# A change to a kernel

A Trainium2 kernel in Tile. Each change is traced through the code before it is run; then its result is given, and at the end why.

## The inputs

From the reference program:

~~~python
D_MODEL = 1024
BATCH = 1
SEQ = 512
DEPTH = 1
ATTN_HEADS = D_MODEL // 256
ATTN_HEAD_DIM = 64
ATTN_V_DIM = 2 * ATTN_HEAD_DIM
ATTN_QK_WIDTH = ATTN_HEADS * 2 * ATTN_HEAD_DIM
ATTN_V_WIDTH = ATTN_HEADS * ATTN_V_DIM
Q_BLOCK = 128
NEG_INF = -1e30
REL_BUCKETS = 32
REL_MAX_DISTANCE = 128
SSM_GROUP_CH = 16
SSM_WIDTH = D_MODEL // 2
SSM_GROUPS = SSM_WIDTH // SSM_GROUP_CH
SSM_STATE = 64
SSM_DT_MIN = 1e-3
SSM_DT_MAX = 1e-1
SSM_EIG_MAX_RE = -1e-4
N_BRANCHES = 2
SPLIT_Q = ATTN_QK_WIDTH
SPLIT_K = SPLIT_Q + ATTN_QK_WIDTH
SPLIT_V = SPLIT_K + ATTN_V_WIDTH
SPLIT_U = SPLIT_V + SSM_WIDTH
IN_WIDTH = SPLIT_U + N_BRANCHES * D_MODEL
MOE_GROUPS = 4
MOE_EXPERTS_PER_GROUP = 8
MOE_EXPERTS = MOE_GROUPS * MOE_EXPERTS_PER_GROUP
MOE_TOP_K = 2
MOE_D_FF = D_MODEL // 2
MOE_BLOCK = 256
NORM_EPS = 1e-6
SUBLN_EPS = 1e-5
kernel_name = 'hybrid_diffattn_s5_hiermoe_block'
~~~

## The kernel

This version passes the check below. Parts that the changes do not touch are left out, as marked.

~~~python
import math
from contextlib import ExitStack
import concourse.bass as bass
import concourse.tile as tile
from concourse import mybir
from concourse._compat import with_exitstack
F32 = mybir.dt.float32
F32R = mybir.dt.float32r
BF16 = mybir.dt.bfloat16
I32 = mybir.dt.int32
AF = mybir.ActivationFunctionType
OP = mybir.AluOpType
AX = mybir.AxisListType
PSUM = bass.MemoryType.PSUM
DRAM = bass.MemoryType.DRAM
T, D = 512, 1024
KC = D // 128
NT = T // 128
NE = 32
CAP = 64
H = 4
NST = 16
MAGIC = 12582912.0
TWO_PI = 2.0 * math.pi
# ... lines 25 to 28 left out
LAMBDA_INIT = 0.8 - 0.6 * math.exp(-0.3 * 0)
SUBLN_EPS = 1e-5
LN2_HI = 0.693359375
LN2_LO = math.log(2.0) - LN2_HI
NWS = 4
NWH = 4
RING = 16
FA, FB = 3, 3
COL = {"c": 0, "bada": 8, "g1": 24, "subg": 32, "lre": 33, "lim": 49, "ls": 65, "dsk": 81, "ident": 85, "sel": 213}
NCOL = 217
CST = {"iota": 0, "ustr": 512, "tri": 640, "tri4": 704, "i64": 720, "tok": 784}
NCST = 792
def _ap(t, off, pat):
    a = t[:] if not isinstance(t, bass.AP) else t
    return bass.AP(tensor=a.tensor, offset=a.offset + off, ap=pat)
@with_exitstack
def hybrid_block(ctx: ExitStack, tc: tile.TileContext, x, cols, cst, ada_a, ada_b, b_rows, bc_rows, lamv, relb,
                 onehot, units, rw, rb, bpad, cpad, w_ein, w_eout, out, dbg=None):
    nc = tc.nc
    V, S, G, TE = nc.vector, nc.scalar, nc.gpsimd, nc.tensor
    dbg = dbg or {}
    def dump(name, t):
        if name in dbg:
            nc.sync.dma_start(dbg[name], t)
    per = ctx.enter_context(tc.tile_pool(name="per", bufs=1))
    psum = ctx.enter_context(tc.tile_pool(name="psum", bufs=1, space=PSUM))
    dram = ctx.enter_context(tc.tile_pool(name="dram", bufs=1, space=DRAM))
    def bank(i, shape=(128, 512), name=None):
        return psum.tile(list(shape), F32, tag=f"b{i}", name=name or f"bank{i}")
    p1 = ExitStack()
    late = p1.enter_context(tc.tile_pool(name="late", bufs=1))
    early = p1.enter_context(tc.tile_pool(name="early", bufs=1))
    mid = p1.enter_context(tc.tile_pool(name="mid", bufs=1))
    def t1(tag, shape, dt=F32, name=None):
        pool = late if tag[:-1] == "tmp" else mid if tag[:-1] in ("BT", "CT", "sgA", "xs") else early
        return pool.tile(list(shape), dt, tag=tag, name=name or tag)
    def tt(o, a, b, op, eng=None):
        (eng or V).tensor_tensor(o, a, b, op=op)
    def ts(o, a, s1, op0, s2=None, op1=None, eng=None):
        (eng or V).tensor_scalar(o, a, s1, s2, op0=op0, **({"op1": op1} if op1 is not None else {}))
    def stt(o, a, s, b, op0, op1, **k):
        V.scalar_tensor_tensor(o, a, s, b, op0=op0, op1=op1, **k)
    def f32(a):
        return a.bitcast(F32)
    colt = per.tile([128, NCOL], F32, name="colt")
    nc.sync.dma_start(colt, cols)
    xs = [per.tile([128, D], F32, name=f"X{i}", tag=f"X{i}") for i in range(NT)]
    for i in range(NT):
        nc.sync.dma_start(xs[i], x[i * 128:(i + 1) * 128, :])
    cstt = per.tile([128, NCST], F32, name="cstt")
    ident = colt[:, COL["ident"]:COL["ident"] + 128]
    iota = cstt[:, 0:512]
    i64 = cstt[:, CST["i64"]:CST["i64"] + 64]
    def col(name, n=1, off=0):
        return colt[:, COL[name] + off:COL[name] + off + n]
    def const(name, v, dt=F32, shape=(128, 1)):
        t = per.tile(list(shape), dt, name=name)
        V.memset(t, v)
        return t
    eps6 = const("eps6", 1e-6)
    halfpi = const("halfpi", math.pi / 2)
    NU = 52
    wu, wst, gate1 = {}, {}, []
    def load(u):
        if u not in wst:
            if u < 48:
                wst[u] = late.tile([128, 1024], F32, tag="WS", bufs=NWS, name=f"ws{u}")
            else:
                wst[u] = per.tile([128, 1024], F32, tag=f"HH{u - 48}", name=f"ws{u}")
            nc.sync.dma_start(wst[u], units[u])
    def unit(u):
        if u in wu:
            return wu[u]
        load(u)
        st = wst[u]
        if u >= 44:
            v = st.rearrange("p (k f) -> p k f", k=2)
            tt(v, v, gate1[0][:, None, 512 * (u >= 48):512 * (u >= 48) + 512].to_broadcast([128, 2, 512]), OP.mult, eng=G)
        hi = mid.tile([128, 1024], F32R, tag="WH", bufs=NWH, name=f"wh{u}")
        lo = mid.tile([128, 1024], F32R, tag="WL", bufs=NWH, name=f"wl{u}")
        S.activation(hi, st, AF.Copy)
        tt(lo, st, f32(hi), OP.subtract)
        wu[u] = [(hi[:, 512 * q:512 * q + 512], lo[:, 512 * q:512 * q + 512]) for q in range(2)]
        return wu[u]
    def ahead(u):
        for v in range(u, min(u + 2, NU)):
            unit(v)
    def blk(b, n=1):
        if b % 8 == 0:
            ahead(b // 8)
        hi, lo = unit(b // 8)[(b % 8) // 4]
        o = 128 * (b % 4)
        return hi[:, o:o + 128 * n], lo[:, o:o + 128 * n]
    def mm3(o, w, xx, start, stop, w_first=True):
        wh, wl = w
        xh, xl = xx
        prs = ((wh, xh), (wh, xl), (wl, xh))
        for i, (a, b) in enumerate(prs):
            if not w_first:
                a, b = b, a
            TE.matmul(o, a, b, start=start and i == 0, stop=stop and i == 2)
    def mm3x(o, st, mv, start, stop):
        (sh, sl), (mh, ml) = st, mv
        for i, (a, b) in enumerate(((sh, mh), (sh, ml), (sl, mh))):
            TE.matmul(o, a, b, start=start and i == 0, stop=stop and i == 2)
    cact = early.tile([128, KC], F32, name="cact")
    S.activation(cact, col("c", 8), AF.Silu)
    c32 = early.tile([128, KC, 32], F32, name="c32")
    V.tensor_copy(c32, cact[:, :, None].to_broadcast([128, KC, 32]))
    def sl(t, i):
        return t[:, i]
    def pair(shape=(128, 2, 512), name="pair"):
        return psum.tile(list(shape), F32, tag="b23", name=name)
    def two(i, name):
        if i == 0:
            return [bank(0, name=name), bank(1, name=name)]
        t = pair(name=name)
        return [t[:, 0], t[:, 1]]
    prm = early.tile([128, 32, NST], F32, name="prm")
    names = ("lr", "st", "mag", "ang", "k", "r", "ar", "sn", "cs", "are", "aim", "fh", "fl", "f2h", "f2l", "den", "nr",
             "cor", "coi", "t0", "t1", "mag2", "a2r", "a2i", "er", "ei", "nei")
    P_ = {n: prm[:, i] for i, n in enumerate(names)}
    lre, lim, lst = col("lre", NST), col("lim", NST), col("ls", NST)
    ki = early.tile([128, NST], I32, name="ki")
    def exp_(o, v, k, r):
        ts(r, v, -87.0, OP.max, 88.0, OP.min)
        ts(k, r, 1.0 / math.log(2.0), OP.mult, MAGIC, OP.add)
        ts(k, k, -MAGIC, OP.add)
        stt(r, k, -LN2_HI, r, OP.mult, OP.add)
        stt(r, k, -LN2_LO, r, OP.mult, OP.add)
        ts(o, r, 1.0 / 5040, OP.mult)
        for f in (720, 120, 24, 6, 2, 1):
            stt(o, o, 1.0 / f, r, OP.add, OP.mult)
        ts(ki, k, 127.0, OP.add)
        ts(ki, ki, 23, OP.logical_shift_left)
        stt(o, o, 1.0, ki.bitcast(F32), OP.add, OP.mult)
    def params_a():
        p = P_
        ts(p["lr"], lre, -1e-4, OP.min)
        exp_(p["st"], lst, p["k"], p["t1"])
        tt(p["t0"], p["lr"], p["st"], OP.mult)
        exp_(p["mag"], p["t0"], p["k"], p["t1"])
        tt(p["ang"], lim, p["st"], OP.mult)
    def params_b():
# ... lines 173 to 183 left out
        S.activation(p["sn"], p["r"], AF.Sin)
        S.activation(p["cs"], p["ar"], AF.Sin, bias=halfpi, scale=-1.0)
        tt(p["are"], p["mag"], p["cs"], OP.mult)
        tt(p["aim"], p["mag"], p["sn"], OP.mult)
        tt(p["mag2"], p["mag"], p["mag"], OP.mult)
# ... lines 189 to 195 left out
        ts(p["k"], p["k"], -MAGIC, OP.add)
        stt(p["f2h"], p["fh"], 2.0, p["k"], OP.mult, OP.subtract)
        tt(p["t0"], p["lr"], p["lr"], OP.mult)
        tt(p["t1"], lim, lim, OP.mult)
# ... lines 200 to 207 left out
        tt(p["t1"], p["nr"], lim, OP.mult)
        tt(p["t0"], p["t0"], p["t1"], OP.subtract)
        tt(p["coi"], p["t0"], p["den"], OP.mult)
        tt(p["t0"], p["are"], p["are"], OP.mult)
        tt(p["t1"], p["aim"], p["aim"], OP.mult)
        tt(p["a2r"], p["t0"], p["t1"], OP.subtract)
        stt(p["a2i"], p["are"], 2.0, p["aim"], OP.mult, OP.mult)
    def w32(a):
        return a[:, :, None].to_broadcast([128, NST, 32])
    def v32(a):
        return a.rearrange("p (t h) -> p t h", h=32)
    def rsqrt(o, v, tmp):
        ts(o.bitcast(I32), v.bitcast(I32), -0.5, OP.mult, 1597463007.0, OP.add)
        for _ in range(3):
            stt(tmp, o, -0.5, v, OP.mult, OP.mult)
            tt(tmp, tmp, o, OP.mult)
            stt(o, tmp, 1.5, o, OP.add, OP.mult)
    st4 = per.tile([128, 4, NT], F32, name="st4")
# ... lines 226 to 228 left out
        S.activation(scr, xs[i], AF.Square, accum_out=st4[:, 0, i:i + 1])
# ... lines 230 to 236 left out
    tx = [late.tile([128, 512], F32, tag="mag", bufs=2, name="tx") for i in range(2)]
    BT = [t1(f"BT{i}", [128, 2, 4, 128], name=f"BT{i}") for i in range(2)]
    CT = [t1(f"CT{i}", [128, 2, NST, 32], name=f"CT{i}") for i in range(2)]
    G0 = early.tile([128, 4, 32], F32, name="G0")
    def cmul(o_re, o_im, a_re, a_im, b_re, b_im, tmp):
        tt(o_re, a_re, b_re, OP.mult)
        tt(tmp, a_im, b_im, OP.mult)
        tt(o_re, o_re, tmp, OP.subtract)
        tt(o_im, a_re, b_im, OP.mult)
        tt(tmp, a_im, b_re, OP.mult)
        tt(o_im, o_im, tmp, OP.add)
    def load_bc():
        nc.sync.dma_start(bp, bpad)
        nc.sync.dma_start(CT[0].rearrange("p r t h -> p r (t h)"), cpad)
    def setup_b():
        cmul(v32(bb[0]), v32(bb[1]), w32(P_["cor"]), w32(P_["coi"]), v32(bp[:, 0]), v32(bp[:, 1]), v32(tx[0]))
        cmul(v32(abb[0]), v32(abb[1]), w32(P_["are"]), w32(P_["aim"]), v32(bb[0]), v32(bb[1]), v32(tx[0]))
    def setup_t():
        for i, e in enumerate((bb, abb)):
            for ri in range(2):
                ps = bank(6, name="bt")
                for c in range(4):
                    TE.transpose(ps[:, c * 128:(c + 1) * 128], e[ri][:, c * 128:(c + 1) * 128], ident)
                S.copy(BT[i][:, ri].rearrange("p c s -> p (c s)"), ps)
# ... lines 261 to 274 left out
    def bT(a, c):
        return a[:, 4 * c:4 * c + 4][:, :, None].to_broadcast([128, 4, 128])
    def table(c):
        tmp = t1(f"tmp{c % 2}", [128, 2, 4, 128], name="tabtmp")
        ph, kk = tmp[:, 0], tmp[:, 1]
        ib = iota[:, None, :128].to_broadcast([128, 4, 128])
        cosT[c] = t1(f"cos{c}", [128, 4, 128])
        sinT[c] = t1(f"sin{c}", [128, 4, 128])
        tt(ph, ib, bT(P_["f2h"], c), OP.mult)
        ts(kk, ph, MAGIC, OP.add, -MAGIC, OP.add)
        tt(ph, ph, kk, OP.subtract)
        tt(kk, ib, bT(P_["f2l"], c), OP.mult)
        tt(ph, ph, kk, OP.add)
        ts(kk, ph, MAGIC, OP.add, -MAGIC, OP.add)
        tt(ph, ph, kk, OP.subtract)
        S.activation(sinT[c], ph, AF.Sin, scale=6.283185)
        stt(kk, ph, -1.0, ph, OP.mult, OP.max)
        S.activation(cosT[c], kk, AF.Sin, bias=halfpi, scale=-TWO_PI)
        s4 = slice(4 * c, 4 * c + 4)
        cmul(P_["er"][:, s4], P_["ei"][:, s4], P_["a2r"][:, s4], P_["a2i"][:, s4], cosT[c][:, :, 127], sinT[c][:, :, 127],
             P_["t0"][:, s4])
    hh = [per.tile([128, 2, T], F32R, tag=f"HH{k}", name=f"hh{k}") for k in range(4)]
    hl = [per.tile([128, 2, T], F32R, tag=f"HL{k}", name=f"hl{k}") for k in range(4)]
    def hT(k):
        return hh[k // 2][:, k % 2], hl[k // 2][:, k % 2]
    ADA_TAGS = [["sgA0", "sgA1", "xs0", "xs1"], [("k0", "k1"), ("k2", "k3"), ("v0", "v1"), ("v2", "v3")],
                [("q0", "q1"), ("q2", "q3"), ("cos2", "sin2"), ("cos3", "sin3")], ["sgA0", "sgA1", "xs0", "xs1"]]
    au = {}
    def load_ada(cc):
        for i in range(4):
            tg = ADA_TAGS[cc][i]
            src_ = ada_a[4 * cc + i]
            if isinstance(tg, str):
                a = t1(tg, [128, 4, 256], name=f"ada{cc}{i}")
                nc.sync.dma_start(a, src_)
                au[cc, i] = [a[:, k] for k in range(4)]
            else:
                au[cc, i] = []
                for h_ in range(2):
# ... lines 314 to 326 left out
    gsc = early.tile([128, 4, 2, 2], F32, name="gsc")
    def mod_quarter(cc):
# ... lines 329 to 335 left out
        row = early.tile([128, 128], F32, tag="mrow", name="mrow")
# ... lines 337 to 344 left out
    def xpose_x(k):
        xTp[k] = bank(7, name="xT")
        for i in range(NT):
            TE.transpose(xTp[k][:, i * 128:(i + 1) * 128], xs[i][:, k * 128:(k + 1) * 128], ident)
    def make_h(k):
        g = gsc[:, k // 2, 0, k % 2:k % 2 + 1]
        s_ = gsc[:, k // 2, 1, k % 2:k % 2 + 1]
        hf = late.tile([128, T], F32, tag="hf", bufs=2, name="hf")
        S.activation(hT(k)[0], xTp[k], AF.Identity, scale=g, bias=s_)
        S.activation(hf, xTp[k], AF.Identity, scale=g, bias=s_)
        tt(hT(k)[1], hf, f32(hT(k)[0]), OP.subtract)
    acc = two(0, "acc0") + two(1, "acc2") + [bank(m, name=f"acc{m}") for m in (4, 5)]
    def group0(k):
        for m in range(6):
            mm3(acc[m], blk(6 * k + m), hT(k), k == 0, k == KC - 1)
# ... lines 360 to 382 left out
    def q_evac(h, ps):
        qT[h] = t1(f"q{h}", [128, T])
        S.activation(qT[h], ps, AF.Copy, scale=0.125)
    q_evac(0, acc[4])
    q_evac(1, acc[5])
# ... lines 388 to 390 left out
    def abank(name="acc"):
        flip[0] ^= 1
        return bank(flip[0], name=name)
    def in_chunk(b0):
        ps = abank()
        for k in range(KC):
            mm3(ps, blk(b0 + k), hT(k), k == 0, k == KC - 1)
            tick()
        return ps
    def do_qk(m):
        ps = in_chunk(48 + 8 * m)
        if m < 2:
            q_evac(2 + m, ps)
        else:
            kT[m - 2] = t1(f"k{m - 2}", [128, T], name=f"kT{m - 2}")
            S.copy(kT[m - 2], ps)
    def do_v():
        ps = [bank(b, name="vps") for b in (0, 1, 5, 6)]
        for k in range(KC):
            xh, xl = hT(k)
            vw = blk(96 + 4 * k, 4)
            for i in range(NT):
                tk = slice(i * 128, (i + 1) * 128)
                mm3x(ps[i], (xh[:, tk], xl[:, tk]), vw, k == 0, k == KC - 1)
                tick()
        for i in range(NT):
            vt[i] = t1(f"v{i}", [128, T], name=f"vt{i}")
            S.copy(vt[i], ps[i])
    SGS = ["BT0", "BT1", "CT0", "CT1"]
    SGA = ["sgA0", "sgA1", "xs0", "xs1"]
    thA, thS = [None] * 4, [None] * 4
    def gate_steps(br, m):
        lst_, tg = ((thA, SGA[m // 2]), (thS, SGS[m // 2]))[br]
        ps = abank()
        for k in range(KC):
            mm3(ps, blk(128 + 64 * br + 8 * m + k), hT(k), k == 0, k == KC - 1)
            yield
        if m % 2 == 0:
            lst_[m // 2] = t1(tg, [128, 2, T], name=f"th{br}{m}")
        S.activation(lst_[m // 2][:, m % 2], ps, AF.Tanh, scale=0.5)
    ygh, ygl = [None] * 4, [None] * 4
    def sh4(a, jj):
        return a[:, 2 * jj:2 * jj + 2, None].to_broadcast([128, 2, 2, 128])
# ... lines 434 to 445 left out
        cs, sn = sh4(cosT[c], jj), sh4(sinT[c], jj)
# ... lines 447 to 453 left out
    def ssm_mag(c):
        mg = late.tile([128, 4, 128], F32, tag="mag", bufs=2, name="mag")
        V.tensor_copy(mg, bT(P_["mag2"], c))
        V.memset(mg[:, :, 0:1], 0.0)
        return mg
    def ssm_scan(c, zz, mg, a):
# ... lines 460 to 463 left out
        if a:
            it = early.tile([128, 4, 4], F32, tag="inj", bufs=2, name="inj")
# ... lines 466 to 472 left out
    def ssm_back(c, zz, x_, jj):
        m12 = t1("tmp0", [128, 2, 2, 2, 128], name="m12")
        m34 = t1("tmp1", [128, 2, 2, 2, 128], name="m34")
        cs, sn = sh4(cosT[c], jj), sh4(sinT[c], jj)
        r4, i4 = (z[:, :, 2 * jj:2 * jj + 2].rearrange("p a j b -> p j a b") for z in zz)
        tt(m12[:, 0], r4, cs, OP.mult)
        tt(m12[:, 1], i4, sn, OP.mult)
        tt(m34[:, 0], i4, cs, OP.mult)
        tt(m34[:, 1], r4, sn, OP.mult)
        for o, m, op in ((x_[0], m12, OP.subtract), (x_[1], m34, OP.add)):
            tt(o[:, 2 * jj:2 * jj + 2, 1:257].rearrange("p j (a b) -> p j a b", a=2), m[:, 0], m[:, 1], op)
    def ssm_states():
        x_ = [t1(f"xs{i}", [128, 4, 257], name="xri"[0:1] + "ri"[i]) for i in range(2)]
        for t in x_:
            V.memset(t[:, :, 0:1], 0.0)
        return x_
    def ssm_y(c, x_):
# ... lines 490 to 502 left out
        f = late.tile([128, T], F32, tag="hf", bufs=2, name="yf")
# ... lines 504 to 511 left out
    def ztiles(c):
        o = 2 * (c % 2)
        return [per.tile([128, 2, 4, 128], F32, tag=f"X{o + i}", name=f"z{i}") for i in range(2)]
# ... lines 515 to 550 left out
    mrd = dram.tile([4, D], F32, name="mrd")
    mvb = {}
    AD_TAGS = ["sgA0", "sgA1", "AD0"]
    def ada_unit(i):
# ... lines 555 to 562 left out
        if k == 7:
            mr = early.tile([128, 256], F32, tag="mr", name="mr")
# ... lines 565 to 567 left out
    oht = late.tile([33, 640], F32, tag="WS", bufs=NWS, name="oht")
    rbt = early.tile([33, H], F32, name="rbt")
    nc.sync.dma_start(oht, onehot)
    nc.sync.dma_start(rbt, relb)
    lamt = early.tile([128, 4, 64], F32, name="lamt")
    nc.sync.dma_start(lamt, _ap(lamv, 0, [[0, 128], [64, 4], [1, 64]]))
    tv = late.tile([4, 640], F32, tag="WS", bufs=NWS, name="tv")
# ... lines 575 to 578 left out
    tvd = dram.tile([4, 640], F32, name="tvd")
    nc.sync.dma_start(tvd, tv)
    bsd = dram.tile([H, 128, T], F32, name="bsd")
    nc.sync.dma_start(bsd, _ap(tvd, 127, [[640, H], [-1, 128], [1, T]]))
    Bt = {}
    def bias_load(h):
        Bt[h] = t1(f"sin{h}", [128, T], name=f"B{h}")
        nc.sync.dma_start(Bt[h], bsd[h])
    lmt = per.tile([128, 8], F32, name="lmt")
# ... lines 588 to 596 left out
    NSTEP, NSSM, NADA = 112, 30, 84
    steps = ssm_steps()
    done = [0]
    def tick():
        n = done[0]
        done[0] += 1
        if n >= NSTEP:
            return
        if (n + 1) * NSSM // NSTEP > n * NSSM // NSTEP:
            next(steps, None)
        if n < NADA and (n + 1) * 32 // NADA > n * 32 // NADA:
            ada_unit(n * 32 // NADA)
# ... lines 609 to 616 left out
    def attn_scores(h, qb):
        if qb == 0:
            r0s[h] = early.tile([128, 5 * NT], F32, tag="r0", bufs=2, name="r0")
        n = 128 * (qb + 1)
        pp = pps[h, qb] = per.tile([128, 2, T], F32, tag=f"X{qb}", name="pp")
        sm = early.tile([128, 8], F32, tag="sm", bufs=4, name="sm")
# ... lines 623 to 635 left out
    def attn_turn(h, qb):
        tp = bank(7, (128, 4, 128), "wtp")
        for kb in range(qb + 1):
            TE.transpose(tp[:, kb], pps[h, qb][:, 0, 128 * kb:128 * kb + 128], ident)
        wTs[h, qb] = t1(f"tmp{qb % 2}", [128, NT, 128], name="wT")
        S.copy(wTs[h, qb][:, :qb + 1], tp[:, :qb + 1])
    def attn_values(h, qb):
        if qb == 0:
            pvs[h] = bank(4 + h % 2, (128, NT, 128), "pv")
            ofs[h] = late.tile([128, NT, 128], F32, tag="mag", bufs=2, name="of")
        r0 = r0s[h]
        for kb in range(qb + 1):
            TE.matmul(pvs[h][:, qb], wTs[h, qb][:, kb], vt[kb][:, 128 * h:128 * h + 128], start=kb == 0, stop=kb == qb)
        S.activation(ofs[h][:, qb], pvs[h][:, qb], AF.Copy, scale=sms[h, qb][:, 6:7])
        V.tensor_tensor_reduce(scr2, ofs[h][:, qb], ofs[h][:, qb], 1.0, 0.0, OP.mult, OP.add, r0[:, 4 + qb:5 + qb])
    def attn_norm(h):
        r0 = r0s[h]
        ts(r0[:, 4:8], r0[:, 4:8], 1.0 / 128, OP.mult, SUBLN_EPS, OP.add)
        rsqrt(r0[:, 8:12], r0[:, 4:8], r0[:, 12:16])
        for qb in range(NT):
            ts(ofs[h][:, qb], ofs[h][:, qb], r0[:, 8 + qb:9 + qb], OP.mult)
    def attn_out(h):
        tp = bank(6, (128, NT, 128), "otp")
        for qb in range(NT):
            TE.transpose(tp[:, qb], ofs[h][:, qb], ident)
        f = late.tile([128, T], F32, tag="hf", bufs=2, name="of")
        yah[h] = t1(f"q{h}", [128, T], F32R, name=f"yah{h}")
        yal[h] = t1(f"k{h}", [128, T], F32R, name=f"yal{h}")
        tpf = tp.rearrange("p a b -> p (a b)")
        S.activation(yah[h], tpf, AF.Copy, scale=g08)
        ts(f, tpf, g08, OP.mult)
        dump(f"o{h}", f)
        tt(yal[h], f, f32(yah[h]), OP.subtract)
    ysh, ysl = [None] * 4, [None] * 4
    def fill_steps():
# ... lines 671 to 673 left out
        for i in range(4):
            pl, pg = two(i % 2, "plg")
            for o, ps in ((0, pg), (4, pl)):
# ... lines 677 to 679 left out
                if ps is pg:
                    th = late.tile([128, T], F32, tag="mag", bufs=2, name="thg")
                    S.activation(th, pg, AF.Tanh, scale=0.5)
            f = late.tile([128, T], F32, tag="hf", bufs=2, name="ysf")
            stt(f, th, 1.0, pl, OP.add, OP.mult)
# ... lines 685 to 687 left out
            S.copy(ysh[i], f)
            tt(ysl[i], f, f32(ysh[i]), OP.subtract)
    fills = fill_steps()
    def fill(n):
        for _ in range(n):
            next(fills, None)
    scr2 = early.tile([128, 128], F32, name="scr2")
    seq = [(h, qb) for h in range(H) for qb in range(NT)]
    NA = len(seq)
    with tc.manual_schedule(engines={mybir.EngineType.PE}):
        for t in range(NA + 3):
            if 2 <= t < NA + 2:
# ... lines 700 to 715 left out
    xs = [per.tile([128, D], F32, name=f"x1_{i}", tag=f"X{i}") for i in range(NT)]
# ... lines 717 to 720 left out
    sh2 = [late.tile([128, T], F32, tag="mag", bufs=2, name=f"sh2{i}") for i in range(2)]
    gate2 = per.tile([128, D], F32, name="gate2")
    g2row = late.tile([128, D], F32, tag="WS", bufs=NWS, name="g2row")
    nc.sync.dma_start(g2row, _ap(bc_rows, 0, [[0, 128], [1, D]]))
    nc.sync.dma_start(gate1[0], _ap(mrd, 0, [[0, 128], [1, D]]))
    for q in range(2):
        nc.sync.dma_start(sh2[q], _ap(mrd, D + T * q, [[0, 128], [1, T]]))
    nc.sync.dma_start(g2s, _ap(mrd, 2 * D, [[0, 128], [1, D]]))
    nc.sync.dma_start(gate2, _ap(mrd, 3 * D, [[0, 128], [1, D]]))
    stt(g2s, g2s, 1.0, g2row, OP.add, OP.mult)
    mh, ml = [None] * 4, [None] * 4
    for i in range(4):
        m2s = []
        for m in (2 * i, 2 * i + 1):
            pA, pS = two(m % 2, "pAS")
            for k in range(4):
                mm3(pA, blk(288 + 8 * m + k), (yah[k], yal[k]), k == 0, k == 3)
# ... lines 738 to 741 left out
            m2 = t1(f"cos{m % 4}", [128, T], name="m2")
            stt(a, thA[i][:, m % 2], 1.0, pA, OP.add, OP.mult)
            stt(b, thS[i][:, m % 2], 1.0, pS, OP.add, OP.mult)
            stt(m2, b, 0.5, a, OP.mult, OP.add)
            dump(f"m2_{m}", m2)
            m2s.append(m2)
        mh[i] = t1(SGA[i], [128, 2, T], F32R, name=f"mh{i}")
        ml[i] = t1(SGS[i], [128, 2, T], F32R, name=f"ml{i}")
        for j in range(2):
            S.activation(mh[i][:, j], m2s[j], AF.Copy, scale=0.5)
            stt(ml[i][:, j], m2s[j], 0.5, f32(mh[i][:, j]), OP.mult, OP.subtract)
    rwt = late.tile([128, KC, 36], F32, name="rwt")
    nc.sync.dma_start(rwt, rw)
    crow = late.tile([128, 36], F32, name="crow")
    nc.sync.dma_start(crow, _ap(rb, 0, [[0, 128], [1, 36]]))
    ubf = late.tile([128, 128], BF16, name="ubf")
    V.tensor_copy(ubf, cstt[:, CST["ustr"]:CST["ustr"] + 128])
    obf = per.tile([128, 128], BF16, name="obf")
    V.memset(obf, 1.0)
    Msum = [per.tile([128, NE], BF16, name=f"Ms{i}") for i in range(NT)]
    Rm = per.tile([128, NT, NE], F32, name="Rm")
    Rk = per.tile([128, NT, NE], F32, name="Rk")
    Cw = per.tile([128, NT, NE], F32, name="Cw")
    cwt = per.tile([128, NT, NE // 2, 6], F32R, name="cwt")
    nx = per.tile([128, NT, 8], F32, name="nx")
    La = per.tile([128, NT, 36], F32, name="La")
    rk32 = per.tile([128, NT, 4, 8], F32, name="rk32")
    oga = per.tile([128, NT, 4], F32, name="oga")
    zz = per.tile([128, 8, NT], F32, name="zz")
    e4 = per.tile([128, NT, 4], F32, name="e4")
    o1, o2 = (per.tile([128, NT, 32], F32, name=a) for a in ("o1", "o2"))
    Ma = per.tile([128, NT, 4, 8], BF16, name="Ma")
    Ma2 = Ma.rearrange("p t g e -> p t (g e)")
    tri8 = cstt[:, CST["tri"]:CST["tri"] + 64].rearrange("p (i j) -> p i j", j=8)
    tri4 = cstt[:, CST["tri4"]:CST["tri4"] + 16].rearrange("p (i j) -> p i j", j=4)
    h2h, h2l, xg_ = ([None] * NT for _ in range(3))
    def n_(i, j):
        return nx[:, i, j:j + 1]
    def inv_norm(i, s_):
        v, y, t = n_(i, 4), n_(i, 5), n_(i, 6)
        S.activation(t, s_, AF.Sqrt, bias=eps6, scale=1.0 / D)
        ts(v, s_, 1.0 / D, OP.mult, 1e-6, OP.add)
        V.reciprocal(y, t)
        stt(t, y, -0.5, v, OP.mult, OP.mult)
        tt(t, t, y, OP.mult)
        stt(n_(i, 7), t, 1.5, y, OP.add, OP.mult)
        return n_(i, 7)
    def rank_of(rk, v, n, g, tri):
        sh_ = [128, g, n, n]
        gt = late.tile(sh_, BF16, tag=f"gt{n}", name="gt")
        eq = late.tile(sh_, BF16, tag=f"eq{n}", name="eq")
        vj, vi = v[:, :, None, :].to_broadcast(sh_), v[:, :, :, None].to_broadcast(sh_)
        tt(gt, vj, vi, OP.is_gt)
        tt(eq, vj, vi, OP.is_equal)
        tt(eq, eq, tri[:, None].to_broadcast(sh_), OP.mult)
        tt(gt, gt, eq, OP.add)
        V.tensor_reduce(rk, gt, axis=AX.X, op=OP.add)
    def x1_part(i, hf_, ps):
        cs = slice(512 * hf_, 512 * hf_ + 512)
        tt(xs[i][:, cs], xs[i][:, cs], ps, OP.add)
        if hf_ == 0:
            xg_[i] = per.tile([128, D], F32, tag=f"HL{i}", name="xg")
        tt(xg_[i][:, cs], xs[i][:, cs], g2s[:, cs], OP.mult, eng=V if hf_ else G)
        S.activation(ps, xs[i][:, cs], AF.Square, accum_out=n_(i, hf_))
        if hf_:
            dump(f"x1_{i}", xs[i])
            tt(n_(i, 2), n_(i, 0), n_(i, 1), OP.add)
            inv_norm(i, n_(i, 2))
    def mtile(k, i):
        tk = slice(128 * i, 128 * i + 128)
        return mh[k // 2][:, k % 2, tk], ml[k // 2][:, k % 2, tk]
    turned, nturn = {}, [0]
    def turn(src_, key):
        nturn[0] ^= 1
        tp = bank(7, (128, 4, 128), "h2tp") if nturn[0] else pair((128, 8, 128), "h2tp")
        for k in range(4):
            TE.transpose(tp[:, k], src_[:, 128 * k:128 * k + 128], ident)
        turned[key] = late.tile([128, 4, 128], F32, tag="hf", bufs=2, name="h2T")
        S.copy(turned[key], tp[:, :4])
    def logits(lp, key, hf_):
        for k in range(4):
            TE.matmul(lp, turned[key][:, k], rwt[:, 4 * hf_ + k], start=k == 0, stop=k == 3, skip_group_check=True)
    P0 = per.tile([128, NT, 2, CAP], F32R, name="P0")
    lp4 = bank(6, (128, NT + 1, 72), "lp4")
    lps = [lp4[:, i, :36] for i in range(NT + 1)]
    def stage_t(i, hf_):
        turn(xg_[i][:, 512 * hf_:512 * hf_ + 512], (i, hf_))
    def stage_l(i, hf_):
        logits(lps[i], (i, hf_), hf_)
        L = La[:, i]
# ... lines 832 to 834 left out
        tt(L, L, lps[i], OP.add)
        stt(L, L, n_(i, 7), crow, OP.mult, OP.add)
        dump(f"lg{i}", L)
        rank_of(rk32[:, i], L[:, 4:36].rearrange("p (g e) -> p g e", e=8), 8, 4, tri8)
        rk4 = late.tile([128, 1, 4], F32, tag="rk4", name="rk4")
        rank_of(rk4, L[:, None, 0:4], 4, 1, tri4)
        ts(oga[:, i], rk4[:, 0], 0.0, OP.is_equal)
        stt(Ma[:, i], rk32[:, i], 2.0, oga[:, i][:, :, None].to_broadcast([128, 4, 8]), OP.is_lt, OP.mult)
    def stage_h(i):
        h2f = late.tile([128, D], F32, tag="WS", bufs=NWS, name="h2f")
        for q in range(2):
            cs = slice(512 * q, 512 * q + 512)
            stt(h2f[:, cs], xg_[i][:, cs], n_(i, 7), sh2[q], OP.mult, OP.add)
        h2h[i] = per.tile([128, D], F32R, tag=f"HH{i}", name=f"h2h{i}")
        h2l[i] = per.tile([128, D], F32R, tag=f"HL{i}", name=f"h2l{i}")
        for q in range(2):
            cs = slice(512 * q, 512 * q + 512)
            S.copy(h2h[i][:, cs], h2f[:, cs])
            tt(h2l[i][:, cs], h2f[:, cs], f32(h2h[i][:, cs]), OP.subtract, eng=G)
    def stage_r(i):
        M = Ma[:, i].rearrange("p g e -> p (g e)")
        rp = lp4[:, i, 36:68]
        TE.matmul(rp, ubf, M, start=True, stop=i == 0, skip_group_check=True)
        if i:
            TE.matmul(rp, obf, Msum[i - 1], start=False, stop=True, skip_group_check=True)
        stt(Rm[:, i], M, -1000.0, rp, OP.mult, OP.add)
        tt(P0[:, i], i64[:, None, :].to_broadcast([128, 2, CAP]), Rm[:, i, 0:2, None].to_broadcast([128, 2, CAP]),
           OP.is_equal)
        if i:
            tt(Msum[i], Msum[i - 1], M, OP.add)
        else:
            V.tensor_copy(Msum[i], M)
        S.copy(Rk[:, i], rp)
    def xg_mm(xg, P, i):
        l = P[:, i].rearrange("p a b -> p (a b)")
        for q in range(2):
            for w, hx in enumerate((h2h, h2l)):
                TE.matmul(xg[q], l, hx[i][:, 512 * q:512 * q + 512], start=i == 0 and w == 0, stop=i == NT - 1 and w == 1)
    def weights():
        lg = La[:, :, 0:4]
        def z3(j, n):
            return zz[:, j][:, :, None].to_broadcast([128, NT, n])
        V.tensor_reduce(zz[:, 0], lg, axis=AX.X, op=OP.max)
        tt(e4, lg, z3(0, 4), OP.subtract)
        S.activation(e4, e4, AF.Exp)
        V.tensor_reduce(zz[:, 1], e4, axis=AX.X, op=OP.add)
        ogb = oga[:, :, :, None].to_broadcast([128, NT, 4, 8])
        stt(o1.rearrange("p t (g e) -> p t g e", e=8), rk32, 0.0, ogb, OP.is_equal, OP.mult)
        tt(o2, Ma2, o1, OP.subtract)
        for j, o in ((0, o1), (1, o2)):
            tt(Cw, La[:, :, 4:36], o, OP.mult)
            V.tensor_reduce(zz[:, 2 + j], Cw, axis=AX.X, op=OP.add)
        tt(zz[:, 4], zz[:, 3], zz[:, 2], OP.subtract)
        S.activation(zz[:, 4], zz[:, 4], AF.Exp)
        stt(zz[:, 5], zz[:, 4], 1.0, zz[:, 1], OP.add, OP.mult)
        V.reciprocal(zz[:, 6], zz[:, 5])
        tt(zz[:, 7], zz[:, 6], zz[:, 4], OP.mult)
        tt(o1, o1, z3(6, 32), OP.mult)
        tt(o2, o2, z3(7, 32), OP.mult)
        tt(Cw, o1, o2, OP.add)
        c4 = Cw.rearrange("p t (q e) -> p t q e", e=2)
        hi = cwt[:, :, :, 0:4:2]
        V.tensor_copy(hi, c4)
        tt(cwt[:, :, :, 1:4:2], c4, f32(hi), OP.subtract)
        V.tensor_copy(cwt[:, :, :, 4:6], cstt[:, CST["tok"]:CST["tok"] + 2 * NT].rearrange("p (t b) -> p t b", b=2)[
            :, :, None, :].to_broadcast([128, NT, NE // 2, 2]))
        cnt = bank(6, (128, NE), "cnt")
        TE.matmul(cnt, obf, Msum[NT - 1], start=True, stop=True)
        V.tensor_reduce(cf, cnt, axis=AX.X, op=OP.max)
        V.tensor_copy(ci, cf)
    cf = per.tile([128, 1], F32, name="cf")
    ci = per.tile([128, 1], I32, name="ci")
    for q in range(2):
        turn(sh2[q], q)
        logits(lps[NT], q, q)
        tt(crow, crow, lps[NT], OP.add)
    def stage_x(i):
        xg_mm(xg0, P0, i)
    tail = [(stage_h, 3), (stage_x, 1), (stage_t, 3, 1), (stage_r, 2), (stage_l, 3, 1), (stage_x, 2), (stage_r, 3), (stage_x, 3)]
    beside = {(0, 4): [(stage_t, 0, 0)], (0, 6): [(stage_t, 1, 0)],
              (1, 0): [(stage_l, 0, 0)], (1, 1): [(stage_t, 2, 0)], (1, 2): [(stage_l, 1, 0)], (1, 3): [(stage_t, 0, 1)],
              (1, 4): [(stage_t, 3, 0)], (1, 5): [(stage_l, 2, 0), (stage_l, 0, 1), (stage_h, 0)], (1, 7): [(stage_l, 3, 0)],
              (2, 2): [(stage_t, 1, 1)], (2, 3): [(stage_r, 0)], (2, 4): [(stage_l, 1, 1), (stage_h, 1)],
              (3, 0): [(stage_x, 0)], (3, 2): [(stage_t, 2, 1)], (3, 3): [(stage_r, 1)],
              (3, 4): [(stage_l, 2, 1), (stage_h, 2)]}
    with tc.manual_schedule(engines={mybir.EngineType.PE}):
        po = two(0, "po") + two(1, "po")
        for k in range(KC):
# ... lines 923 to 930 left out
        for i in range(NT):
# ... lines 932 to 940 left out
            if i == 2:
                xg0[:] = [bank(4 + q, name="xg") for q in range(2)]
        for f, *a in tail:
            f(*a)
    dump("Rm", Rm)
    p1.close()
    p2 = ctx.enter_context(tc.tile_pool(name="p2", bufs=1, reuse_waits="tile"))
    p2r = ctx.enter_context(tc.tile_pool(name="p2r", bufs=1, reuse_waits="tile"))
    NP = NE // 2
    ring = {}
    nring = [0]
    def slot(name):
        nring[0] += 1
        return p2r.tile([128, 2, D], F32, tag=f"r{nring[0] % RING}", name=name)
    def fetch(p):
        if p >= NP or p in ring:
            return
        r = []
        for q in range(6):
            for e in range(2):
                t = slot(f"w{p}_{q}_{e}")
                src_ = w_ein[2 * p + e, 256 * q:256 * q + 256] if q < 4 else w_eout[2 * p + e, 256 * (q - 4):256 * (q - 3)]
                nc.sync.dma_start(t, src_.rearrange("(k p) f -> p k f", p=128))
                r.append(t)
        ring[p] = r
    disp = {}
    def xpose(dst, src_, n, b):
        for q in range(0, n, 4):
            tp = bank(b + (q // 4) % 2, (128, 4, 128), "xtp")
            for k in range(4):
                TE.transpose(tp[:, k], src_[:, 128 * (q + k):128 * (q + k) + 128], ident)
            (S.copy if q else V.tensor_copy)(dst[:, q:q + 4], tp)
    def dispatch(p):
        if p:
            P = p2.tile([128, NT, 2, CAP], F32R, tag="P", name="P")
            tt(P, i64[:, None, None, :].to_broadcast([128, NT, 2, CAP]),
               Rm[:, :, 2 * p:2 * p + 2, None].to_broadcast([128, NT, 2, CAP]), OP.is_equal)
            xg = [bank(4 + q, name="xg") for q in range(2)]
            for i in range(NT):
                xg_mm(xg, P, i)
        else:
            P, xg = P0, xg0
        xsb = p2.tile([128, D], F32, tag="xsb", name="xsb")
        for q in range(2):
            (S.copy if q else V.tensor_copy)(xsb[:, 512 * q:512 * q + 512], xg[q])
        xT = p2.tile([128, KC, 128], F32, tag="xT", bufs=2, name="xT")
        xpose(xT, xsb, KC, 6)
        return xT, P
    def places(p, xT, P):
        ix = bank(6, (128, 6), "ix")
        for i in range(NT):
            TE.matmul(ix, P[:, i].rearrange("p a b -> p (a b)"), cwt[:, i, p], start=i == 0, stop=i == NT - 1)
        ws = p2.tile([128, 8], F32, tag="ws", bufs=3, name="ws")
        V.tensor_copy(ws[:, 0:6], ix)
        for e in range(2):
            r = slice(64 * e, 64 * e + 64)
            tt(ws[r, 6:7], ws[r, 2 * e:2 * e + 1], ws[r, 2 * e + 1:2 * e + 2], OP.add)
        ts(ws[:, 7:8], ws[:, 4:5], -1.0, OP.add)
        PT = p2.tile([128, T], F32R, tag="PT", bufs=2, name="PT")
        ts(PT, iota, ws[:, 7:8], OP.is_equal)
        disp[p] = (xT, ws, PT)
    def act(hid):
        a = p2.tile([128, 512], F32, tag="yf", bufs=2, name="sa")
        S.activation(a, hid[0], AF.Silu)
        tt(a, a, hid[1], OP.mult)
        hT_ = p2.tile([128, 4, 128], F32, tag="P", name="hT")
        xpose(hT_, a, 4, 7)
        return hT_
    def combine(p, yb, then=None):
        xT, ws, PT = disp[p]
        ys = []
        for q in range(2):
            cs = slice(512 * q, 512 * q + 512)
            yf = p2.tile([128, 512], F32, tag="yf", bufs=2, name="yf")
            stt(yf, yb[q], ws[:, 6:7], gate2[:, cs], OP.mult, OP.mult)
            yh = p2.tile([128, 512], F32R, tag="yh", bufs=2, name="yh")
            yl = p2.tile([128, 512], F32R, tag="yl", bufs=2, name="yl")
            S.copy(yh, yf)
            tt(yl, yf, f32(yh), OP.subtract)
            ys.append((yh, yl))
        for i, q in [(i, q) for i in range(NT) for q in range(2)] if then else [(i, q) for q in range(2) for i in range(NT)]:
            cs = slice(512 * q, 512 * q + 512)
            ps = bank(4 + (i + (q if then else 0)) % 2, name="cb")
            for w in range(2):
                TE.matmul(ps, PT[:, 128 * i:128 * i + 128], ys[q][w], start=w == 0, stop=w == 1)
            tt(xs[i][:, cs], xs[i][:, cs], ps, OP.add)
            if then and q == 1:
                then(i)
    def overflow():
        cov = p2.tile([128, NT, NE], F32, tag="P", name="cov")
        ts(cov, Rk, float(CAP), OP.is_ge)
        tt(cov, cov, Cw, OP.mult)
        covd = dram.tile([NE, 128, NT], F32, name="covd")
        for i in range(NT):
            nc.sync.dma_start(covd[:, :, i].rearrange("e p -> p e"), cov[:, i])
        with tc.For_i(0, NE) as e:
            cv = p2.tile([128, NT], F32, tag="cv", name="cv")
            nc.sync.dma_start(cv, covd[bass.ds(e, 1)].rearrange("e p t -> p (e t)"))
            for i in range(NT):
                xsb = p2.tile([128, D], F32, tag="xsb", name="oxs")
                tt(xsb, f32(h2h[i]), f32(h2l[i]), OP.add)
                xT = p2.tile([128, KC, 128], F32, tag="xT", bufs=2, name="oxT")
                xpose(xT, xsb, KC, 6)
                hid = [bank(q, name="ohid") for q in range(2)]
                for kq in range(4):
                    w = slot("ow")
                    nc.sync.dma_start(w, w_ein[bass.ds(e, 1), 256 * kq:256 * kq + 256].rearrange("e (k p) f -> p (e k) f", p=128))
                    for kk in range(2):
                        k = 2 * kq + kk
                        for q in range(2):
                            TE.matmul(hid[q], xT[:, k], w[:, kk, 512 * q:512 * q + 512], start=k == 0, stop=k == KC - 1)
                hT_ = act(hid)
                yb = [bank(4 + q, name="oyb") for q in range(2)]
                for fq in range(2):
                    w = slot("ow")
                    nc.sync.dma_start(w, w_eout[bass.ds(e, 1), 256 * fq:256 * fq + 256].rearrange("e (k p) f -> p (e k) f", p=128))
                    for kk in range(2):
                        f = 2 * fq + kk
                        for q in range(2):
                            TE.matmul(yb[q], hT_[:, f], w[:, kk, 512 * q:512 * q + 512], start=f == 0, stop=f == 3)
                for q in range(2):
                    cs = slice(512 * q, 512 * q + 512)
                    yf = p2.tile([128, 512], F32, tag="yf", bufs=2, name="oyf")
                    stt(yf, yb[q], cv[:, i:i + 1], gate2[:, cs], OP.mult, OP.mult)
                    tt(xs[i][:, cs], xs[i][:, cs], yf, OP.add)
    p2r.tile([128, 2, D], F32, tag="r0", name="low")
    sp = ctx.enter_context(tc.manual_schedule(engines={mybir.EngineType.SP}))
    fetch(0)
    fetch(1)
    got = dispatch(0)
    pend = None
    for p in range(NP):
        fetch(p)
        fetch(p + 1)
        xT = got[0]
        hid = [bank(q, name="hid") for q in range(2)]
        for k in range(KC):
            for q in range(2):
                for e in range(2):
                    TE.matmul(hid[q][64 * e:64 * e + 64], xT[:, k, 64 * e:64 * e + 64],
                              ring[p][2 * (k // 2) + e][:, k % 2, 512 * q:512 * q + 512], start=k == 0, stop=k == KC - 1,
                              skip_group_check=True)
        if p == 0:
            weights()
            places(0, *got)
        if pend is not None:
            combine(*pend)
        if p + 1 < NP:
            got = dispatch(p + 1)
            places(p + 1, *got)
        hT_ = act(hid)
        if p == NP - 1:
            ov = nc.values_load(ci[0:1, 0:1], min_val=0, max_val=2 * T)
            with tc.If(ov > CAP):
                overflow()
        yb = two(1, "yb")
        for f in range(4):
            for q in range(2):
                for e in range(2):
                    TE.matmul(yb[q][64 * e:64 * e + 64], hT_[:, f, 64 * e:64 * e + 64],
                              ring[p][8 + 2 * (f // 2) + e][:, f % 2, 512 * q:512 * q + 512], start=f == 0, stop=f == 3,
                              skip_group_check=True)
        pend = (p, yb)
    fg = slot("fg")[:, 0]
    nc.sync.dma_start(fg, _ap(bc_rows, D, [[0, 128], [1, D]]))
    def finish(i):
        fo = slot("fo")
        S.activation(fo[:, 1], xs[i], AF.Square, accum_out=n_(i, 2))
        r_ = inv_norm(i, n_(i, 2))
        stt(fo[:, 0], xs[i], r_, fg, OP.mult, OP.mult)
        nc.sync.dma_start(out[128 * i:128 * i + 128, :], fo[:, 0])
    combine(*pend, then=finish)
_INS = []
def _layout(inputs):
# ... lines 1115 to 1117 left out
    L = {}
# ... lines 1119 to 1121 left out
    def colv(v):
        return v.reshape(-1, 128).T
    def states(v):
        return v.reshape(NST, 2, 64).transpose(1, 2, 0).reshape(128, NST)
# ... lines 1126 to 1136 left out
    L["cst"] = np.concatenate([
        np.tile(iot, (128, 1)), np.triu(np.ones((128, 128), f), 1),
        np.tile(np.tril(np.ones((8, 8), f), -1).reshape(1, 64), (128, 1)),
        np.tile(np.tril(np.ones((4, 4), f), -1).reshape(1, 16), (128, 1)), np.tile(iot[:64] - 1000, (128, 1)), tok], 1)
# ... lines 1141 to 1159 left out
    def kblocks(m):
        return [m[:, :, 128 * j:128 * j + 128].transpose(0, 1, 2) for j in range(m.shape[2] // 128)]
# ... lines 1162 to 1166 left out
    def bym(mat):
        for m in range(mat.shape[2] // 128):
            for kc in range(mat.shape[0]):
                blocks.append(mat[kc, :, 128 * m:128 * m + 128])
# ... lines 1171 to 1197 left out
    cp = np.zeros((2, 2, 64, NST, 2, 16), f)
    for n_, (bm, cm) in enumerate((("ssm_b_re", "ssm_c_re"), ("ssm_b_im", "ssm_c_im"))):
        bb = g[bm][0].reshape(NST, 2, 64, 16)
        cc = g[cm][0].reshape(NST, 2, 16, 64)
        for j in range(2):
            bp[n_, j, :, :, j] = bb[:, j].transpose(1, 0, 2)
            cp[n_, j, :, :, j] = cc[:, j].transpose(2, 0, 1)
    L["bpad"] = bp.reshape(2, 128, 512).transpose(1, 0, 2)
# ... lines 1206 to 1209 left out
def kernel(**inputs):
    import numpy as np
    import concourse.bacc as bacc
    from concourse.bass_utils import run_bass_kernel_spmd
    arrays = _layout(inputs)
    nc = bacc.Bacc("TRN2", target_bir_lowering=False, num_devices=1, dynamic_dma_scratch_size=1024)
    args = [nc.dram_tensor(k, a.shape, mybir.dt.from_np(a.dtype), kind="ExternalInput").ap() for k, a in arrays.items()]
    o = nc.dram_tensor("out", (T, D), F32, kind="ExternalOutput").ap()
    with tile.TileContext(nc, schedule_with_timeline_sim=True) as tc:
        hybrid_block(tc, *args, o)
    r = run_bass_kernel_spmd(nc, [arrays], core_ids=[0])
    return r.results[0]["out"].reshape(1, T, D)
~~~

## The check

Each version is built for the chip and then run in the instruction-level simulator with its race detector on. The run must end, and the outputs must be finite and agree with the reference within bounds. A version can fail by a data race, a semaphore race, a deadlock, NaN or inf, wrong values, a read of memory that it has not written, or a refusal by the build. The simulator fills memory that was never written with NaN and refuses most reads of bytes that still belong to an earlier tile. Tile gives a tile its slot at its first write; tiles of one tag take their slots in the order in which the code first writes them, while other ready work may be reordered; a deadlock over slots is found when the kernel is built.

## Change 1, to the kernel above

~~~diff
--- before.py
+++ after.py
@@ -63,7 +63,7 @@
         pool = late if tag[:-1] == "tmp" else mid if tag[:-1] in ("BT", "CT", "sgA", "xs") else early
         return pool.tile(list(shape), dt, tag=tag, name=name or tag)
     def tt(o, a, b, op, eng=None):
-        (eng or V).tensor_tensor(o, a, b, op=op)
+        return (eng or V).tensor_tensor(o, a, b, op=op)
     def ts(o, a, s1, op0, s2=None, op1=None, eng=None):
         (eng or V).tensor_scalar(o, a, s1, s2, op0=op0, **({"op1": op1} if op1 is not None else {}))
     def stt(o, a, s, b, op0, op1, **k):
@@ -91,10 +91,7 @@
     wu, wst, gate1 = {}, {}, []
     def load(u):
         if u not in wst:
-            if u < 48:
-                wst[u] = late.tile([128, 1024], F32, tag="WS", bufs=NWS, name=f"ws{u}")
-            else:
-                wst[u] = per.tile([128, 1024], F32, tag=f"HH{u - 48}", name=f"ws{u}")
+            wst[u] = late.tile([128, 1024], F32, tag="WS", bufs=NWS, name=f"ws{u}")
             nc.sync.dma_start(wst[u], units[u])
     def unit(u):
         if u in wu:
@@ -293,10 +290,9 @@
         s4 = slice(4 * c, 4 * c + 4)
         cmul(P_["er"][:, s4], P_["ei"][:, s4], P_["a2r"][:, s4], P_["a2i"][:, s4], cosT[c][:, :, 127], sinT[c][:, :, 127],
              P_["t0"][:, s4])
-    hh = [per.tile([128, 2, T], F32R, tag=f"HH{k}", name=f"hh{k}") for k in range(4)]
-    hl = [per.tile([128, 2, T], F32R, tag=f"HL{k}", name=f"hl{k}") for k in range(4)]
+    hh, hl = (per.tile([128, KC, T], F32R, tag=a, name=a) for a in ("hh", "hl"))
     def hT(k):
-        return hh[k // 2][:, k % 2], hl[k // 2][:, k % 2]
+        return hh[:, k], hl[:, k]
     ADA_TAGS = [["sgA0", "sgA1", "xs0", "xs1"], [("k0", "k1"), ("k2", "k3"), ("v0", "v1"), ("v2", "v3")],
                 [("q0", "q1"), ("q2", "q3"), ("cos2", "sin2"), ("cos3", "sin3")], ["sgA0", "sgA1", "xs0", "xs1"]]
     au = {}
@@ -728,7 +724,7 @@
     nc.sync.dma_start(g2s, _ap(mrd, 2 * D, [[0, 128], [1, D]]))
     nc.sync.dma_start(gate2, _ap(mrd, 3 * D, [[0, 128], [1, D]]))
     stt(g2s, g2s, 1.0, g2row, OP.add, OP.mult)
-    mh, ml = [None] * 4, [None] * 4
+    mh, ml = (per.tile([128, NT, D], F32R, tag=a, name=b) for a, b in (("hh", "mh"), ("hl", "ml")))
     for i in range(4):
         m2s = []
         for m in (2 * i, 2 * i + 1):
@@ -745,11 +741,11 @@
             stt(m2, b, 0.5, a, OP.mult, OP.add)
             dump(f"m2_{m}", m2)
             m2s.append(m2)
-        mh[i] = t1(SGA[i], [128, 2, T], F32R, name=f"mh{i}")
-        ml[i] = t1(SGS[i], [128, 2, T], F32R, name=f"ml{i}")
         for j in range(2):
-            S.activation(mh[i][:, j], m2s[j], AF.Copy, scale=0.5)
-            stt(ml[i][:, j], m2s[j], 0.5, f32(mh[i][:, j]), OP.mult, OP.subtract)
+            cs = slice(256 * i + 128 * j, 256 * i + 128 * j + 128)
+            v = m2s[j].rearrange("p (i t) -> p i t", t=128)
+            S.activation(mh[:, :, cs], v, AF.Copy, scale=0.5)
+            stt(ml[:, :, cs], v, 0.5, f32(mh[:, :, cs]), OP.mult, OP.subtract)
     rwt = late.tile([128, KC, 36], F32, name="rwt")
     nc.sync.dma_start(rwt, rw)
     crow = late.tile([128, 36], F32, name="crow")
@@ -800,7 +796,7 @@
         cs = slice(512 * hf_, 512 * hf_ + 512)
         tt(xs[i][:, cs], xs[i][:, cs], ps, OP.add)
         if hf_ == 0:
-            xg_[i] = per.tile([128, D], F32, tag=f"HL{i}", name="xg")
+            xg_[i] = late.tile([128, D], F32, tag="WS", bufs=NWS, name="xg")
         tt(xg_[i][:, cs], xs[i][:, cs], g2s[:, cs], OP.mult, eng=V if hf_ else G)
         S.activation(ps, xs[i][:, cs], AF.Square, accum_out=n_(i, hf_))
         if hf_:
@@ -808,9 +804,9 @@
             tt(n_(i, 2), n_(i, 0), n_(i, 1), OP.add)
             inv_norm(i, n_(i, 2))
     def mtile(k, i):
-        tk = slice(128 * i, 128 * i + 128)
-        return mh[k // 2][:, k % 2, tk], ml[k // 2][:, k % 2, tk]
-    turned, nturn = {}, [0]
+        ks = slice(128 * k, 128 * k + 128)
+        return mh[:, i, ks], ml[:, i, ks]
+    turned, nturn, last = {}, [0], [None]
     def turn(src_, key):
         nturn[0] ^= 1
         tp = bank(7, (128, 4, 128), "h2tp") if nturn[0] else pair((128, 8, 128), "h2tp")
@@ -841,12 +837,11 @@
         ts(oga[:, i], rk4[:, 0], 0.0, OP.is_equal)
         stt(Ma[:, i], rk32[:, i], 2.0, oga[:, i][:, :, None].to_broadcast([128, 4, 8]), OP.is_lt, OP.mult)
     def stage_h(i):
-        h2f = late.tile([128, D], F32, tag="WS", bufs=NWS, name="h2f")
+        h2f = xg_[i]
+        h2h[i], h2l[i] = mh[:, i], ml[:, i]
         for q in range(2):
             cs = slice(512 * q, 512 * q + 512)
-            stt(h2f[:, cs], xg_[i][:, cs], n_(i, 7), sh2[q], OP.mult, OP.add)
-        h2h[i] = per.tile([128, D], F32R, tag=f"HH{i}", name=f"h2h{i}")
-        h2l[i] = per.tile([128, D], F32R, tag=f"HL{i}", name=f"h2l{i}")
+            stt(h2f[:, cs], h2f[:, cs], n_(i, 7), sh2[q], OP.mult, OP.add)
         for q in range(2):
             cs = slice(512 * q, 512 * q + 512)
             S.copy(h2h[i][:, cs], h2f[:, cs])
@@ -858,7 +853,7 @@
         if i:
             TE.matmul(rp, obf, Msum[i - 1], start=False, stop=True, skip_group_check=True)
         stt(Rm[:, i], M, -1000.0, rp, OP.mult, OP.add)
-        tt(P0[:, i], i64[:, None, :].to_broadcast([128, 2, CAP]), Rm[:, i, 0:2, None].to_broadcast([128, 2, CAP]),
+        last[0] = tt(P0[:, i], i64[:, None, :].to_broadcast([128, 2, CAP]), Rm[:, i, 0:2, None].to_broadcast([128, 2, CAP]),
            OP.is_equal)
         if i:
             tt(Msum[i], Msum[i - 1], M, OP.add)
@@ -910,7 +905,8 @@
         tt(crow, crow, lps[NT], OP.add)
     def stage_x(i):
         xg_mm(xg0, P0, i)
-    tail = [(stage_h, 3), (stage_x, 1), (stage_t, 3, 1), (stage_r, 2), (stage_l, 3, 1), (stage_x, 2), (stage_r, 3), (stage_x, 3)]
+    tail = [(stage_x, 1), (stage_t, 3, 1), (stage_r, 2), (stage_h, 3), (stage_l, 3, 1), (stage_x, 2), (stage_r, 3),
+            (stage_x, 3)]
     beside = {(0, 4): [(stage_t, 0, 0)], (0, 6): [(stage_t, 1, 0)],
               (1, 0): [(stage_l, 0, 0)], (1, 1): [(stage_t, 2, 0)], (1, 2): [(stage_l, 1, 0)], (1, 3): [(stage_t, 0, 1)],
               (1, 4): [(stage_t, 3, 0)], (1, 5): [(stage_l, 2, 0), (stage_l, 0, 1), (stage_h, 0)], (1, 7): [(stage_l, 3, 0)],
@@ -984,9 +980,8 @@
         for q in range(2):
             (S.copy if q else V.tensor_copy)(xsb[:, 512 * q:512 * q + 512], xg[q])
         xT = p2.tile([128, KC, 128], F32, tag="xT", bufs=2, name="xT")
-        xpose(xT, xsb, KC, 6)
-        return xT, P
-    def places(p, xT, P):
+        return xT, P, xsb
+    def places(p, xT, P, xsb):
         ix = bank(6, (128, 6), "ix")
         for i in range(NT):
             TE.matmul(ix, P[:, i].rearrange("p a b -> p (a b)"), cwt[:, i, p], start=i == 0, stop=i == NT - 1)
@@ -1003,6 +998,8 @@
         a = p2.tile([128, 512], F32, tag="yf", bufs=2, name="sa")
         S.activation(a, hid[0], AF.Silu)
         tt(a, a, hid[1], OP.mult)
+        return a
+    def act_turn(a):
         hT_ = p2.tile([128, 4, 128], F32, tag="P", name="hT")
         xpose(hT_, a, 4, 7)
         return hT_
@@ -1049,7 +1046,7 @@
                         k = 2 * kq + kk
                         for q in range(2):
                             TE.matmul(hid[q], xT[:, k], w[:, kk, 512 * q:512 * q + 512], start=k == 0, stop=k == KC - 1)
-                hT_ = act(hid)
+                hT_ = act_turn(act(hid))
                 yb = [bank(4 + q, name="oyb") for q in range(2)]
                 for fq in range(2):
                     w = slot("ow")
@@ -1064,10 +1061,11 @@
                     stt(yf, yb[q], cv[:, i:i + 1], gate2[:, cs], OP.mult, OP.mult)
                     tt(xs[i][:, cs], xs[i][:, cs], yf, OP.add)
     p2r.tile([128, 2, D], F32, tag="r0", name="low")
-    sp = ctx.enter_context(tc.manual_schedule(engines={mybir.EngineType.SP}))
+    ctx.enter_context(tc.manual_schedule(engines={mybir.EngineType.SP, mybir.EngineType.PE}))
     fetch(0)
     fetch(1)
     got = dispatch(0)
+    xpose(got[0], got[2], KC, 6)
     pend = None
     for p in range(NP):
         fetch(p)
@@ -1080,19 +1078,18 @@
                     TE.matmul(hid[q][64 * e:64 * e + 64], xT[:, k, 64 * e:64 * e + 64],
                               ring[p][2 * (k // 2) + e][:, k % 2, 512 * q:512 * q + 512], start=k == 0, stop=k == KC - 1,
                               skip_group_check=True)
+        a = act(hid)
         if p == 0:
-            weights()
+            with tc.issue_after(last[0].ins):
+                weights()
             places(0, *got)
         if pend is not None:
             combine(*pend)
         if p + 1 < NP:
             got = dispatch(p + 1)
             places(p + 1, *got)
-        hT_ = act(hid)
-        if p == NP - 1:
-            ov = nc.values_load(ci[0:1, 0:1], min_val=0, max_val=2 * T)
-            with tc.If(ov > CAP):
-                overflow()
+            xpose(got[0], got[2], KC, 6)
+        hT_ = act_turn(a)
         yb = two(1, "yb")
         for f in range(4):
             for q in range(2):
@@ -1101,6 +1098,9 @@
                               ring[p][8 + 2 * (f // 2) + e][:, f % 2, 512 * q:512 * q + 512], start=f == 0, stop=f == 3,
                               skip_group_check=True)
         pend = (p, yb)
+    ov = nc.values_load(ci[0:1, 0:1], min_val=0, max_val=2 * T)
+    with tc.If(ov > CAP):
+        overflow()
     fg = slot("fg")[:, 0]
     nc.sync.dma_start(fg, _ap(bc_rows, D, [[0, 128], [1, D]]))
     def finish(i):
~~~

### Trace

1. Hunks in order.
- `tt` returns its instruction.
- `load`: units 48 to 51 move from tags HH0..3 to tag WS (4 slots of 4 KiB).
- hh and hl: four 4 KiB tiles each become one `[128, KC, T]` tile each, tags "hh" and "hl".
- mh and ml: from the SGA/SGS tags to `[128, NT, D]` tiles in "hh"/"hl", with a new index layout.
- `xg_[i]`: from HL{i} to WS. `mtile` is re-indexed. `last` is added.
- `stage_h`: works in place on xg and writes h2h/h2l over mh/ml.
- `stage_r`: stores `last[0]`. The tail list is reordered.
- `dispatch`: returns xsb, and its xpose moves to the caller. `places` takes four arguments.
- `act` is split into `act` and `act_turn`.
- Phase 2 puts PE under manual order beside SP. `act` moves before `combine`, `issue_after` wraps `weights`, and `overflow` moves after the loop.

2. Space. hh was 4 x 2 x 512 x 4 = 16 KiB per partition, and 8 x 512 x 4 = 16 KiB now. hl is the same. mh is 4 x 1024 x 4 = 16 KiB in the same tag. WS keeps four slots. No growth in the printed lines.

3. mh layout. For i=0, j=0, cs is 0:128 and `v` is `p (i t)` with 4 token tiles, so `mh[:, tok, 0:128]` gets chunk 0. For i=1, j=1, cs is 384:512, chunk 3. For i=3, j=1, cs is 896:1024, chunk 7. `mtile(k, i)` reads `mh[:, i, 128k:128k+128]`, which is chunk k of token tile i. Writer and reader agree, and source and output are both [128, 4, 128].

4. Does mh take "hh" while h is still needed? Its first write is in the mixing loop. The gates read hT through blocks 128 to 255 (units 16 to 31), while the mix reads blocks from 288 (unit 36). thA and thS are consumed by that same loop. The release of hh depends on reads traced earlier, so mh's first write waits for them and no later reader is printed.

5. In-place `stage_h`. The question is whether any transpose reads xg after `stt(h2f[:, cs], h2f[:, cs], n_(i, 7), sh2[q], ...)`. Tile 0: stage_t(0,0) at (0,4), stage_t(0,1) at (1,3), stage_h(0) at (1,5). Tile 1: (0,6), (2,2), then (2,4). Tile 2: (1,1), (3,2), then (3,4). Tile 3: (1,4), then in the tail `(stage_t, 3, 1), (stage_r, 2), (stage_h, 3)`. The old tail had stage_h(3) first, and the reorder closes that. Input and output are the same fp32 elements, in one instruction with two tensor streams, so there is no shifted overlap.

6. h2h over mh. stage_h(0) writes `mh[:, 0]` at (1,5), after row 0's matmuls; stage_h(3) comes after row 3. The writes wait on those tracked reads. stage_x(0) at (3,0) follows stage_h(0); stage_x(1), (2), (3) in the tail follow stage_h(1), (2), (3). P0[2] and P0[3] come from stage_r before their stage_x. Bitcasts of `mh[:, i]` slices are of the kind already used on hT's views.

7. WS capacity. Four xg tiles can be live together: `(stage_t, 3, 0)` at (1,4) needs xg_[3], while xg_[0] is freed only by stage_h(0) at (1,5). That fills all four slots. If units 49 to 51 were first written after xg_[3], they would wait for stage_h(0), which needs row 0 of the second half, which needs those units: a cycle. If they are staged before xg's first writes, each WS slot frees once hi and lo exist, and WH has four slots for 48 to 51 as 44 to 47 finish. The calls that fix the order (lines 923 to 940, and any separate `load`) are left out. This stays a risk, not a finding.

8. Tag "yf" has two slots. At p=1, `sa` holds one until `act_turn(a)`, which PE now issues after `combine(0)`. combine writes yf for q=0 and then q=1. Does q=1 need sa's slot, a PE cycle? The q=0 yf is released by `S.copy(yh, yf)` and `tt(yl, yf, ...)`, neither of which needs PE beyond the previous combine's yh/yl reads. Slots come from a free pool, so q=1 takes the slot of q=0. A strict rotation would hang here. The free pool closes it.

9. Tag "P" has one slot. P(p+1) is written in dispatch after hT(p-1)'s last reader, the yb(p-1) matmuls, earlier on PE. `places(p + 1)` finishes P before hT(p) is written in act_turn. xsb (one slot) is read by xpose before the next dispatch. xT has two slots: xT(p) and xT(p+1). PT has two: PT(p-1) is consumed by combine before places(p+1) writes PT(p+1).

10. PSUM under PE order. At p=0: xpose uses b6/b7, hid b0/b1, cnt b6, ix b6. Afterwards come combine on b4/b5, xg on b4/b5, ix on b6, xpose on b6/b7, act_turn on b7, yb on b23. Each reuse waits for a ScalarE or VectorE reader of an earlier PE result, never a later PE instruction. The Trainium skill's PSUM page warns that two engines in one bank and quadrant collide; these are successive tiles of one tag, so the release orders them. hid is now read sooner, before hid(p+1).

11. SP against PE. fetch(1) needs ring slots of pair 0, freed by hid(0) and yb(0); no SP instruction stands between those matmuls and their inputs. At p=15 nothing new is fetched.

12. `issue_after(last[0].ins)`: the last stage_r is i=3, so `last[0]` is the VectorE comparison for P0[3], traced before weights. The edge points backwards, and nothing that the comparison needs waits for `weights`, so it makes no cycle. `cnt` and `ci` are written at p=0.

13. overflow after the loop. ci is long written. yb(15) stays in b23, and overflow uses banks 0, 1 and 4 to 7. cov takes "P" after hT(15), and the ow slots follow pair 15's reads. Cw, Rk, h2h and h2l live in `per`. The additions into xs commute with combine(15). `act_turn(act(hid))` matches the new split.

14. Weighing. No printed line yields a certain fault. The riskiest new access is the in-place xg, closed by the new tail with `(stage_t, 3, 1)` before `(stage_h, 3)`; next is yf, closed by the free pool. The remaining exposure is a slot deadlock over WS, resting on unseen lines. The forecast is a pass, with deadlock as the main alternative.

Verdict before the run: it passes the check (chance of passing: 64 in 100).

### Result

The version passed the check.

## Why change 1 passed

A near version deadlocked:

~~~text
DeadlockException: Deadlock detected!
Tile cov_6718 (needed by I-6717, BassTileConditionalBlock from kernel.py::1094) is waiting for a slot of tag 'P' of pool 'p2' (bufs=1); all of that tag's slots are held by hT_6696.
If the tiles on a line above must be live at the same time, raise bufs= for their tag or give some of them another tag.
  line 1218, in kernel: with tile.TileContext(nc, schedule_with_timeline_sim=True) as tc:
~~~

From that version to this one:

~~~diff
--- before.py
+++ after.py
@@ -906,5 +906,6 @@
     def stage_x(i):
         xg_mm(xg0, P0, i)
-    tail = [(stage_h, 3), (stage_x, 1), (stage_t, 3, 1), (stage_r, 2), (stage_l, 3, 1), (stage_x, 2), (stage_r, 3), (stage_x, 3)]
+    tail = [(stage_x, 1), (stage_t, 3, 1), (stage_r, 2), (stage_h, 3), (stage_l, 3, 1), (stage_x, 2), (stage_r, 3),
+            (stage_x, 3)]
     beside = {(0, 4): [(stage_t, 0, 0)], (0, 6): [(stage_t, 1, 0)],
               (1, 0): [(stage_l, 0, 0)], (1, 1): [(stage_t, 2, 0)], (1, 2): [(stage_l, 1, 0)], (1, 3): [(stage_t, 0, 1)],
@@ -1090,8 +1091,4 @@
             xpose(got[0], got[2], KC, 6)
         hT_ = act_turn(a)
-        if p == NP - 1:
-            ov = nc.values_load(ci[0:1, 0:1], min_val=0, max_val=2 * T)
-            with tc.If(ov > CAP):
-                overflow()
         yb = two(1, "yb")
         for f in range(4):
@@ -1102,4 +1099,7 @@
                               skip_group_check=True)
         pend = (p, yb)
+    ov = nc.values_load(ci[0:1, 0:1], min_val=0, max_val=2 * T)
+    with tc.If(ov > CAP):
+        overflow()
     fg = slot("fg")[:, 0]
     nc.sync.dma_start(fg, _ap(bc_rows, D, [[0, 128], [1, D]]))
~~~

The tightest place is tag "P" of pool `p2`, one slot shared by `P`, `hT` and `cov`. At p = 15 `hT_ = act_turn(a)` fills it, and only the `yb` matmuls read that tile last. In this version the loop ends with those matmuls and `pend = (p, yb)`; `tc.If(ov > CAP)` and `overflow()` are traced after it. The slot can therefore be released before the block begins.

The near version traced the block between `act_turn(a)` and `yb = two(1, "yb")`. Its message names the holder and the waiter: `cov_6718`, needed by the conditional block `I-6717`, waits for "P", held by `hT_6696`. The message does not name the missing readers; they are likely the `yb` matmuls. The block contains PE matmuls and is scheduled as one unit, while `manual_schedule(engines={mybir.EngineType.SP, mybir.EngineType.PE})` keeps PE in traced order. The readers stand behind a block that waits for them.

The kernel before the change also had the block before `yb`, but held only SP in order there. PE was free to run those matmuls first, which likely protected it (that schedule is not printed). The deciding rule, release before reuse in a one-slot tag under fixed PE order, comes from the code and the message.

On a chip. No chip run of this version is shown, and a pass in the simulator leaves that open.

The trace in hindsight. The forecast was right. Step 13 decided it with "cov takes "P" after hT(15)", though it did not say that fixed PE order makes the move necessary, and step 14 ranked xg and yf above it.

Step 11 is false at "freed by hid(0) and yb(0)". Pair 0 takes tags r1 to r12; fetch(1) takes r13, r14, r15, r0 and r1 to r8. The reused r1 to r8 are the eight `w_ein` tiles, read by `hid` only, so `yb(0)` frees none of them.

Step 7 rested on left-out lines; the pass settles its WS deadlock doubt for this build. Step 8's yf doubt is settled likewise.

To carry over. When an engine is put under manual order, check each conditional block that contains its instructions: every one-slot tag written inside must have its previous tile's last reader on that engine traced before the block.
